# A change to a kernel

A Trainium2 kernel in raw Bass. Each change is traced through the code before it is run; then its result is given, and at the end why.

## The inputs

From the reference program:

~~~python
D_MODEL = 2048
BATCH = 1
SEQ = 256
DEPTH = 1
HEAD_DIM = 64
NSA_WIDTH = D_MODEL // 2
NSA_HEADS = NSA_WIDTH // HEAD_DIM
NSA_KV_HEADS = NSA_HEADS // 4
NSA_KV_WIDTH = NSA_KV_HEADS * HEAD_DIM
CMP_BLOCK = 32
CMP_STRIDE = 16
CMP_HIDDEN = 4 * HEAD_DIM
SEL_BLOCK = 64
SEL_TOPK = 16
WINDOW = 512
Q_BLOCK = 128
SEL_FORCE = 1.0e4
MLSTM_WIDTH = D_MODEL // 4
MLSTM_HEADS = 4
MLSTM_HEAD_DIM = MLSTM_WIDTH // MLSTM_HEADS
MLSTM_CHUNK = 64
MLSTM_CONV = 4
CONV_CHANNELS = D_MODEL // 4
CONV_WIDTH = 31
MIX_WIDTH = NSA_WIDTH + MLSTM_WIDTH + CONV_CHANNELS
IN_SPLITS = (NSA_WIDTH, NSA_KV_WIDTH, NSA_KV_WIDTH, NSA_KV_WIDTH, NSA_KV_WIDTH, NSA_KV_WIDTH, NSA_KV_WIDTH, 3 * NSA_HEADS, MLSTM_WIDTH, MLSTM_WIDTH, MLSTM_WIDTH, MLSTM_WIDTH, MLSTM_HEADS, MLSTM_HEADS, 2 * CONV_CHANNELS)
IN_WIDTH = sum(IN_SPLITS)
N_GROUPS = 4
EXPERTS_PER_GROUP = 8
N_EXPERTS = N_GROUPS * EXPERTS_PER_GROUP
EXPERT_HIDDEN = D_MODEL // 4
TOP_K_INNER = 2
MOE_BLOCK = 128
NORM_EPS = 1e-6
~~~

The reference program's inputs, by name, type and shape:

~~~text
x: float32 [1, 256, 2048]
attn_norm_g: float32 [1, 2048]
w_in: float32 [1, 2048, 5688]
cmp_pos_k: float32 [1, 32, 64]
cmp_w1_k: float32 [1, 2048, 256]
cmp_w2_k: float32 [1, 256, 64]
cmp_pos_v: float32 [1, 32, 64]
cmp_w1_v: float32 [1, 2048, 256]
cmp_w2_v: float32 [1, 256, 64]
nsa_out_g: float32 [1, 1024]
mlstm_conv_w: float32 [1, 4, 1024]
mlstm_conv_b: float32 [1, 1024]
mlstm_i_bias: float32 [1, 4]
mlstm_f_bias: float32 [1, 4]
mlstm_out_g: float32 [1, 512]
conv_w: float32 [1, 31, 512]
conv_b: float32 [1, 512]
conv_ln_g: float32 [1, 512]
conv_ln_b: float32 [1, 512]
w_out: float32 [1, 2048, 2048]
ffn_norm_g: float32 [1, 2048]
router_w_group: float32 [1, 2048, 4]
router_b_group: float32 [1, 4]
router_w_expert: float32 [1, 2048, 32]
router_b_expert: float32 [1, 4, 8]
expert_w_gate: float32 [1, 32, 2048, 512]
expert_w_up: float32 [1, 32, 2048, 512]
expert_w_down: float32 [1, 32, 512, 2048]
final_norm_g: float32 [2048]
~~~

## The kernel

This version passes the check below. Parts that the changes do not touch are left out, as marked.

~~~python
from contextlib import ExitStack
import concourse.bass as bass
import numpy as np
from concourse import mybir
F32 = mybir.dt.float32
I32 = mybir.dt.int32
ALU = mybir.AluOpType
ACT = mybir.ActivationFunctionType
AX = mybir.AxisListType.X
P = 128
T = 256
TT = T // P
D = 2048
DK = D // P
DH = 64
HEADS, GROUPS, HPG = 16, 4, 4
CMP_N, CMP_J = 15, 16
ML_H, ML_D = 4, 128
CT = 4
TAPS, ML_TAPS = 31, 4
EPS, LN_EPS = 1e-6, 1e-5
NEG = -1.0e30
E, EG, EI = 32, 4, 8
SLOTS = 64
RING = 6
QUAD = 4
NQUAD = E // QUAD
CHUNKS = 6
BLOCKS = (2 * T - 1) // SLOTS
# ... lines 30 to 36 left out
SMALL = WIDTH["gate"] + WIDTH["mi"] + WIDTH["mf"]
# ... lines 38 to 67 left out
CHUNK_SLOT = [3, 4, 0, 5, 1, 2]
CHUNK_DMAS = [2, 2, 2, 2, 1, 1]
CHUNK_INC = [16 * n for n in CHUNK_DMAS]
# ... lines 71 to 89 left out
def build(nc, x, attn_norm_g, w_in, cmp_pos_k, cmp_w1_k, cmp_w2_k, cmp_pos_v, cmp_w1_v, cmp_w2_v, nsa_out_g,
# ... lines 91 to 93 left out
    with ExitStack() as ctx:
        def sb(name, shape, dt=F32, stack=ctx):
            return stack.enter_context(nc.sbuf_tensor(name, shape, dt))
        def sem(name):
            return ctx.enter_context(nc.semaphore(name))
        PS = ctx.enter_context(nc.psum_tensor("PS", [P, 8, 512], F32))
        ring = sb("ring", [P, RING, DK, 256])
        x1 = sb("x1", [P, TT, D])
        ident = sb("ident", [P, P])
        ones = sb("ones", [P, P])
        upto = sb("upto", [P, P])
        before = sb("before", [P, P])
        small_c = sb("small_c", [P, 8])
        EPS_C, LN_EPS_C, ONE_C, ZERO_C = (small_c[:, i:i + 1] for i in range(4))
        st = sb("st", [P, 16])
        countdown = sb("countdown", [P, E])
        slot_id = sb("slot_id", [P, SLOTS])
# ... lines 111 to 113 left out
        rout_b = sb("rout_b", [P, EG + E])
# ... lines 115 to 149 left out
        cin = att[:, 0:CT * 286].rearrange("p (c t) -> p c t", c=CT)
        m_in = att[:, 1152:1152 + 8 * 259].rearrange("p (c t) -> p c t", c=8)
        blk = att[:, 1152:1152 + 2 * CMP_J * 60].rearrange("p (b j n) -> p b j n", b=2, j=CMP_J)
        sc = att[:, :].rearrange("p (u h b k) -> p u h b k", u=2, h=HPG, b=2)
        osq = att[:, 0:2048]
        oroot_b = att[:, 2048:4096]
# ... lines 156 to 164 stand in the diff
        Hs = sb("Hs", [P, 512])
        sg = sb("sg", [P, 4, SLOTS])
# ... lines 167 to 172 stand in the diff
        ovt = sb("ovt", [E, 4])
# ... lines 174 to 181 stand in the diff
        w2_loaded = sem("w2_loaded")
        bias_loaded = sem("bias_loaded")
        router_loaded = sem("router_loaded")
        gain_loaded = sem("gain_loaded")
        fing_loaded = sem("fing_loaded")
        w_loaded = [sem(f"w_loaded{s}") for s in range(RING)]
# ... lines 188 to 209 left out
        dve_step = sem("dve_step")
# ... lines 211 to 250 left out
        out_done = sem("out_done")
        out_added = sem("out_added")
        ffn_ssq = sem("ffn_ssq")
        ffn_root = sem("ffn_root")
        xn_ready = sem("xn_ready")
        xn_turned = sem("xn_turned")
        xnT_ready = sem("xnT_ready")
        logits_done = sem("logits_done")
# ... lines 259 to 264 stand in the diff
        blocks_ready = sem("blocks_ready")
# ... lines 266 to 272 stand in the diff
        w_used = [sem(f"w_used{c}") for c in range(CHUNKS)]
        h_saved = sem("h_saved")
        h_turned_e = sem("h_turned_e")
        silu_done = sem("silu_done")
        hid_ready = sem("hid_ready")
        y_saved_a = sem("y_saved_a")
        y_saved_d = sem("y_saved_d")
        sw_filled = sem("sw_filled")
        sw_saved = sem("sw_saved")
        sc_filled = sem("sc_filled")
        sc_added = sem("sc_added")
# ... lines 284 to 305 left out
        def chunk_parts(e, c):
            dst = ring_flat[:, CHUNK_SLOT[c], :]
# ... lines 308 to 314 left out
        slot_total = [0] * RING
# ... lines 316 to 320 left out
        for first, _ in OUT_SLOTS:
# ... lines 322 to 324 left out
        def _(sp):
            for t in range(TT):
                sp.dma_start(x1[:, t, :], x[0, t * P:(t + 1) * P, :]).then_inc(x_loaded, 16)
            sp.wait_ge(par_loaded, 16 * PAR_DMAS)
            for n, name in enumerate(SLABS):
                if n >= RING:
                    sp.wait_ge(unit_done, units_through(n - RING))
                dst = ring[:, n % RING, :, :]
                if name == "small":
                    gate = COL["gate"]
                    ig = COL["mi"]
                    sp.dma_start(dst[:, :, 0:48], w_in_v[:, :, gate:gate + 48]).then_inc(small_loaded, 16)
                    sp.dma_start(dst[:, :, 48:56], w_in_v[:, :, ig:ig + 8]).then_inc(w_loaded[n % RING], 16)
                elif name in w1_v:
                    sp.dma_start(dst, w1_v[name]).then_inc(w_loaded[n % RING], 16)
                else:
                    c = COL[name[:-1]] + 256 * int(name[-1])
                    sp.dma_start(dst, w_in_v[:, :, c:c + 256]).then_inc(w_loaded[n % RING], 16)
            last_use = {n % RING: units_through(n) for n in range(len(SLABS))}
            for m, pair in enumerate(OUT_SLOTS):
# ... lines 345 to 348 left out
                for half, s in enumerate(pair):
                    cols = slice(512 * m + 256 * half, 512 * m + 256 * half + 256)
# ... lines 351 to 358 left out
            for c in range(CHUNKS):
                sp.wait_ge(out_done, TT * [2, 2, 3, 3, 4, 4][c])
                load_chunk(0, c, w_loaded[CHUNK_SLOT[c]])
            looped = (E - 1) // QUAD
            with sp.Fori(0, looped) as q:
                for i in range(1, QUAD + 1):
                    for c in range(CHUNKS):
                        sp.wait_ge(w_used[c], q * QUAD + i)
                        load_chunk(bass.ds(q * QUAD + i, 1), c, w_loaded[CHUNK_SLOT[c]])
            for e in range(looped * QUAD + 1, E):
                for c in range(CHUNKS):
                    sp.wait_ge(w_used[c], e)
                    load_chunk(e, c, w_loaded[CHUNK_SLOT[c]])
            sp.wait_ge(blocks_ready, 2)
            with sp.Fori(0, BLOCKS) as b:
                active = sp.value_load(blk_i[0:1, bass.ds(b + 2 * BLOCKS, 1)], min_val=0, max_val=1)
                e = sp.value_load(blk_i[0:1, bass.ds(b, 1)], min_val=0, max_val=E - 1)
                with sp.If(active > 0):
                    for c in range(CHUNKS):
                        sp.wait_ge(w_used[c], E)
                        load_chunk(bass.ds(e, 1), c, ov_loaded[c])
                    sp.wait_ge(ov_end, b + 1)
                    sp.sem_inc(ov_left, 1)
                with sp.Else():
                    for c in range(CHUNKS):
                        sp.sem_inc(ov_loaded[c], CHUNK_INC[c])
            for t in range(TT):
                sp.wait_ge(fin_ready, t + 1)
                sp.dma_start(out[0, t * P:(t + 1) * P, :], x1[:, t, :]).then_inc(stored, 16)
            sp.wait_ge(stored, 16 * TT)
        @block.gpsimd
        def _(pool):
            done = [0]
            def step(ins):
                done[0] += 1
                ins.then_inc(const_step, 1)
                pool.wait_ge(const_step, done[0])
# ... lines 396 to 409 left out
            triangle(cmask[:, :], 0, NEG, -1, 1)
            for i in range(2):
                step(pool.iota(dist[:, i, :], [[1, P]], base=-P * (1 - i), channel_multiplier=-1,
                               allow_small_or_imprecise_dtypes=True))
            triangle(dist[:, 1, :], 0, NEG, -1, 1)
            for t in range(TT):
                step(pool.iota(dist_c[:, t, :], [[16, 16]], base=31 - P * t, channel_multiplier=-1,
                               allow_small_or_imprecise_dtypes=True))
                triangle(dist_c[:, t, :], P * t - 31, NEG, -16, 1)
            step(pool.memset(dist_c[:, :, CMP_N:16], NEG))
# ... lines 420 to 423 left out
            step(pool.iota(countdown[:, :], [[-1, E]], base=E, channel_multiplier=0,
                           allow_small_or_imprecise_dtypes=True))
            step(pool.iota(slot_id[:, :], [[1, SLOTS]], base=0, channel_multiplier=0,
                           allow_small_or_imprecise_dtypes=True))
            step(pool.iota(row_id[:, :], [[0, 1]], base=0, channel_multiplier=1,
                           allow_small_or_imprecise_dtypes=True))
# ... lines 430 to 435 stand in the diff
            pe.wait_ge(par_loaded, 16 * PAR_DMAS)
            pe.transpose(PS[:, 0, 0:PAR_ROWS], prow[0:PAR_ROWS, :], ident[0:PAR_ROWS, 0:PAR_ROWS])
            pe.transpose(PS[:, 1, 0:TAP_ROWS], trow[0:TAP_ROWS, :], ident[0:TAP_ROWS, 0:TAP_ROWS])\
                .then_inc(par_turned, 1)
            for f in range(8):
# ... lines 441 to 532 left out
            def project(u):
# ... lines 534 to 545 left out
                for k in range(DK):
                    if kind == "rows":
                        cols = SMALL if part == "small" else 256
                        dst, lhs, rhs = b[:, 0:cols], hT[:, k, i * P:(i + 1) * P], w[:, k, 0:cols]
# ... lines 550 to 555 left out
                    elif kind == "hidden":
                        r = 64 * (part == "w1v")
                        dst, lhs, rhs = b[r:r + 60, 0:256], blk[:, r // 64, k, :], w[:, k, :]
                    else:
                        dst, lhs, rhs = b[:, 0:T], w[:, k, i * P:(i + 1) * P], hT[:, k, :]
# ... lines 561 to 626 left out
            def out_part(v, features, first, last):
                m, t = v // TT, v % TT
                a, b = OUT_SLOTS[m]
                pe.wait_ge(w_loaded[a], out_at[m])
# ... lines 631 to 635 left out
                if last:
                    mm.then_inc(out_done, 1)
# ... lines 638 to 645 left out
            def turn_chunk(m):
                pe.wait_ge(out_added, TT * (m + 1))
                for f in range(2):
                    if m == 0:
                        pe.wait_ge(out_added, 4)
# ... lines 651 to 657 left out
            def route_chunk(m):
                pe.wait_ge(xnT_ready, 2 * (m + 1))
                for k in range(4 * m, 4 * m + 4):
                    for t in range(TT):
                        mm = pe.matmul(PS[:, t, 0:EG + E], xnT[:, k, t * P:(t + 1) * P], roww[:, k, :],
                                       start=(k == 0), stop=(k == DK - 1))
                return mm
            everything = list(range(DK))
# ... lines 666 to 674 left out
            route_chunk(1)
            route_chunk(2)
            turn_chunk(3)
            route_chunk(3).then_inc(logits_done, 1)
            pe.wait_ge(picks_ready, 1)
# ... lines 680 to 703 stand in the diff
                    for u in range(2):
                        mm = pe.matmul(PS[64 * u:64 * u + 64, 0, :], XG[:, 4 * c + j, i * SLOTS:(i + 1) * SLOTS],
                                       w[:, u, j, :], start=(c == 0 and j == 0), stop=(c == 3 and j == 3))
                return mm
            def hidden_turn():
                for k in range(4):
                    mm = pe.transpose(PS[:, 1, k * P:(k + 1) * P], Hs[:, k * P:(k + 1) * P], ident[:, :])
                return mm
            def down(c):
                w = ring_flat[:, CHUNK_SLOT[c], :].rearrange("p (j n) -> p j n", j=2)
                for j in range(2):
                    k = 2 * (c - 4) + j
                    for b in range(2):
                        for half in range(2):
                            mm = pe.matmul(PS[64 * half:64 * half + 64, 2 + b, :], hTe[:, k, :],
                                           w[:, j, half * 1024 + b * 512:half * 1024 + (b + 1) * 512],
                                           start=(k == 0), stop=(k == 3))
                return mm
            def scatter(pair, t, cols, rows=P):
                for b in range(2):
                    mm = pe.matmul(PS[:, 4 + b, :], SW[0:rows, pair, t * P:(t + 1) * P],
                                   Y2[0:rows, pair, (2 * cols + b) * 512:(2 * cols + b + 1) * 512],
                                   start=True, stop=True)
                mm.then_inc(sc_filled, 1)
            def turn_weights(rows, pairs):
                for pair in range(pairs):
                    for t in range(TT):
                        mm = pe.transpose(
# ... lines 732 to 774 stand in the diff
                    pe.wait_ge(ov_sel, b + 1)
                    for f in range(8):
                        if f >= 2:
                            pe.wait_ge(ov_act, b * OV_ACT + (f - 1))
                        for k in (2 * f, 2 * f + 1):
                            for t in range(TT):
                                mm = pe.matmul(PS[:, 6 + f % 2, (k % 2) * 256:(k % 2) * 256 + SLOTS],
                                               xn[:, t, k, :], sel[:, t, 0, :], start=(t == 0), stop=(t == TT - 1))
                        mm.then_inc(ov_pe, 1)
                    for t in range(TT):
                        if t == 0:
                            pe.wait_ge(ov_act, b * OV_ACT + 7)
                        mm = pe.transpose(PS[:, 6, t * P:(t + 1) * P],
                                          selw[:, t, 0:2, :].rearrange("p a b -> p (a b)"), ident[:, :])
                    mm.then_inc(ov_pe, 1)
                    pe.wait_ge(ov_act, b * OV_ACT + 8)
                    for c in range(4):
                        pe.wait_ge(ov_loaded[c], b * CHUNK_INC[c] + CHUNK_INC[c])
                        mm = gate_up(0, c)
                    mm.then_inc(ov_pe, 1)
                    pe.wait_ge(ov_act, b * OV_ACT + 10)
                    hidden_turn().then_inc(ov_pe, 1)
                    pe.wait_ge(ov_dve, b * OV_DVE + 1)
                    for c in range(4, 6):
                        pe.wait_ge(ov_loaded[c], b * CHUNK_INC[c] + CHUNK_INC[c])
# ... lines 800 to 802 left out
                    for i in range(4):
                        t, cols = i // 2, i % 2
# ... lines 805 to 812 left out
                    pe.sem_inc(ov_left, 1)
                with pe.Else():
                    pe.sem_inc(ov_pe, OV_PE)
        @block.scalar
        def _(act):
            def load_rows(dst, src, done=par_loaded):
                act.dma_start(dst, src).then_inc(done, 16)
# ... lines 820 to 837 left out
            def step(ins):
                act_n[0] += 1
                ins.then_inc(act_step, 1)
                act.wait_ge(act_step, act_n[0])
# ... lines 842 to 922 left out
            def save_unit(u):
# ... lines 924 to 926 left out
                if part == "cg":
                    dst, f = cgs[:, c, :], ACT.Sigmoid
                elif part == "ca":
                    dst = cin[:, c, TAPS - 1:]
                elif part in ("mq", "mk"):
                    dst = m_in[:, c + 4 * (part == "mk"), ML_TAPS - 1:]
# ... lines 933 to 936 left out
                elif part == "mv":
                    dst = mv[:, i, s * 256:(s + 1) * 256]
                elif part == "mo":
                    dst, f = mo[:, i, s * 256:(s + 1) * 256], ACT.Sigmoid
                elif part in ("kc", "vc"):
                    dst = kcv[:, i + 2 * (part == "vc"), :]
                elif part in ("ks", "kw"):
                    c0 = 16 + P * (part == "kw")
                    dst = keys[:, i, c0:c0 + 384].rearrange("d (t k) -> d t k", k=P)[:, ::2, :]
                    b = b.rearrange("d (t k) -> d t k", t=TT)
                elif part in ("vs", "vw"):
                    dst = vals[:, int(part == "vw"), i, :]
                elif part == "q":
                    dst, scale = nsa_q[:, 4 * s + i, :], DH ** -0.5
                else:
                    r = 64 * (part == "w1v")
                    dst, b, f = hid[r:r + 60, 0:256], b[r:r + 60], ACT.Silu
# ... lines 954 to 1013 left out
            for v in range(4 * TT):
# ... lines 1015 to 1020 left out
                act.wait_ge(out_added, v + 1)
                act.activation(att[:, v * 512:(v + 1) * 512], x1[:, t, m * 512:(m + 1) * 512], ACT.Square,
                               bias=ZERO_C, accum_out=ssq[:, t, m:m + 1]).then_inc(ffn_ssq, 1)
            act.wait_ge(ffn_summed, 1)
            act.activation(st[:, 8:10], st[:, 6:8], ACT.Sqrt, bias=EPS_C, scale=1.0 / D).then_inc(ffn_root, 1)
            copy_chunk(3)
# ... lines 1027 to 1040 stand in the diff
                    act.wait_ge(g_filled, q * 8 + (f + 1))
                    save_gather(f, QUAD * SLOTS)
                for i in range(QUAD):
                    act.wait_ge(w_used[3], q * QUAD + (i + 1))
                    act.activation(Hs[:, :], PS[:, 0, :], ACT.Copy).then_inc(h_saved, 1)
                    act.wait_ge(h_turned_e, q * QUAD + (i + 1))
                    act.wait_ge(hid_ready, q * QUAD + (i + 1))
                    act.activation(sg[:, :, :], HT[:, :, 0:SLOTS], ACT.Silu, bias=ZERO_C).then_inc(silu_done, 1)
                    act.wait_ge(w_used[5], q * QUAD + (i + 1))
                    r = 64 * (i % 2)
                    act.activation(Y2[r:r + 64, i // 2, 0:1024],
                                   PS[0:64, 2:4, :].rearrange("p a b -> p (a b)"), ACT.Copy).then_inc(y_saved_a, 1)
                    if i == 1:
# ... lines 1054 to 1059 stand in the diff
                    for f in range(8):
                        act.wait_ge(ov_pe, b * OV_PE + (f + 1))
                        save_gather(f, SLOTS)
                    act.wait_ge(ov_pe, b * OV_PE + 9)
                    act.activation(SW[0:64, 0, :], PS[0:64, 6, 0:T], ACT.Copy).then_inc(ov_act, 1)
                    act.wait_ge(ov_pe, b * OV_PE + 10)
                    act.activation(Hs[:, :], PS[:, 0, :], ACT.Copy).then_inc(ov_act, 1)
                    act.wait_ge(ov_pe, b * OV_PE + 11)
                    act.activation(sg[:, :, :], HT[:, :, 0:SLOTS], ACT.Silu, bias=ZERO_C).then_inc(ov_act, 1)
                    act.wait_ge(ov_pe, b * OV_PE + 12)
                    for half in range(2):
                        act.activation(Y2[0:64, 0, 1024 * half:1024 * (half + 1)],
# ... lines 1072 to 1074 left out
                    act.sem_inc(ov_left, 1)
                with act.Else():
                    act.sem_inc(ov_act, OV_ACT)
            act.wait_ge(ov_end, BLOCKS)
# ... lines 1079 to 1081 left out
            act.activation(st[:, 12:14], st[:, 10:12], ACT.Sqrt, bias=EPS_C, scale=1.0 / D).then_inc(fin_root, 1)
        @block.vector
        def _(dve):
            dve_n = [0]
            def step(ins):
                dve_n[0] += 1
                ins.then_inc(dve_step, 1)
                dve.wait_ge(dve_step, dve_n[0])
# ... lines 1090 to 1096 left out
            for t in range(TT):
                dve.tensor_scalar(hn[:, t, :], x1[:, t, :], st[:, 4 + t:5 + t], None, ALU.mult).then_inc(hn_ready, 1)
# ... lines 1099 to 1105 left out
            for j in range(TAPS):
                for c in range(CT):
                    src, w = cin[:, c, j:j + T], taps[:, j * CT + c:j * CT + c + 1]
                    if j == 0:
                        ins = dve.tensor_scalar(cacc[:, c, :], src, w, col("conv_b", c), ALU.mult, ALU.add)
                    else:
                        dve.wait_ge(conv_step, CT * (j - 1) + c + 1)
                        ins = dve.scalar_tensor_tensor(out=cacc[:, c, :], in0=src, scalar=w, in1=cacc[:, c, :],
                                                       op0=ALU.mult, op1=ALU.add)
                    ins.then_inc(conv_step, 1)
            dve.wait_ge(unit_saved, units_with("mk"))
            for j in range(ML_TAPS):
                for c in range(8):
                    src = m_in[:, c, j:j + T]
                    w = col("mconv_w", 8 * j + c)
                    if j == 0:
                        ins = dve.tensor_scalar(mqk[:, c, :], src, w, col("mconv_b", c), ALU.mult, ALU.add)
                    else:
                        dve.wait_ge(mconv_step, 8 * (j - 1) + c + 1)
                        ins = dve.scalar_tensor_tensor(out=mqk[:, c, :], in0=src, scalar=w, in1=mqk[:, c, :],
                                                       op0=ALU.mult, op1=ALU.add)
                    ins.then_inc(mconv_step, 1)
# ... lines 1128 to 1148 left out
            for t in range(TT):
                ins = dve.tensor_tensor(diag[:, t, :].rearrange("p (h s) -> p h s", h=ML_H),
# ... lines 1151 to 1158 left out
            for b in range(2):
                for g in range(GROUPS):
                    for half in range(2):
                        r = 64 * (g % 2)
                        base = kcv[r:r + 64, 2 * b + g // 2, :]
                        src = bass.AP(base.tensor, base.offset + half, [list(base.ap[0]), [2, CMP_J], [16, CMP_N]])
                        step(dve.tensor_copy(blk[64 * half:64 * half + 64, b, :, g * CMP_N:(g + 1) * CMP_N], src))
            for b, name in enumerate(("pos_k", "pos_v")):
                pos = par[:, PAR[name]:PAR[name] + CMP_J].unsqueeze(2).broadcast_to([P, CMP_J, 60])
                ins = dve.tensor_tensor(blk[:, b, :, :], blk[:, b, :, :], pos, ALU.add)
# ... lines 1169 to 1182 left out
            for h in range(ML_H):
                dve.wait_ge(qk_done, h + 1)
                dve.wait_ge(decay_ready, 2 * (h + 1))
                flat = gmb[:, h, :, :].rearrange("p a b -> p (a b)")
# ... lines 1187 to 1199 left out
            def biases(a):
# ... lines 1201 to 1204 left out
                for i in range(HPG):
                    slope = SLOPES[(2 * p + g) * HPG + i]
                    for part in range(t + 1):
# ... lines 1208 to 1214 left out
                        dve.scalar_tensor_tensor(out=sc[:, u, i, :, part * P:(part + 1) * P], in0=d, scalar=slope,
                                                 in1=b[:, off:off + 256].rearrange("p (a b) -> p a b", a=2),
                                                 op0=ALU.mult, op1=ALU.add).then_inc(biased, 1)
# ... lines 1218 to 1223 left out
            def gated(a):
# ... lines 1225 to 1232 left out
                for i in range(HPG):
                    for br in range(2):
                        s = sc[:, u, i, br, 0:w]
                        ins = dve.tensor_scalar(s, s, rs[:, u, 2, i, 1 + br:2 + br], None, ALU.mult)
                s = sc_c[:, u, :, :]
                dve.tensor_tensor(s, s, rs[:, u, 2, :, 0:1].broadcast_to([P, HPG, 16]), ALU.mult).then_inc(p_ready, 1)
# ... lines 1239 to 1261 left out
            dve.tensor_reduce(ml[:, 10, :, :], sq, AX, ALU.add).then_inc(hm_sq, 1)
# ... lines 1263 to 1273 left out
            dve.tensor_tensor(mo_v, mo_v, ml[:, 11, :, :].unsqueeze(3).broadcast_to([P, TT, ML_H, P]), ALU.mult)\
                .then_inc(hm_norm, 1)
            dve.wait_ge(router_loaded, 16 * ROUTER_DMAS)
            dve.tensor_tensor(roww[:, :, :], roww[:, :, :],
                              ffn_gc[:, :, :].rearrange("p c j -> p (c j)").unsqueeze(2)
                              .broadcast_to([P, DK, EG + E]), ALU.mult).then_inc(roww_ready, 1)
            for v in range(4 * TT):
                m, t = v // TT, v % TT
# ... lines 1282 to 1311 stand in the diff
                step(dve.tensor_reduce(rt[:, top, :], scores_, AX, ALU.max))
                step(dve.tensor_tensor(one, scores_, wide(top, n), ALU.is_equal))
                step(dve.tensor_tensor(one, one, low.unsqueeze(1).broadcast_to([P, TT, n]), ALU.mult))
                step(dve.tensor_reduce(rt[:, 15, :], one, AX, ALU.max))
# ... lines 1316 to 1331 stand in the diff
            step(dve.tensor_scalar(rt[:, 5, :], rt[:, 10, :], 1.0, None, ALU.add))
# ... lines 1333 to 1390 stand in the diff
                    add_scattered(i % 2, 0, sc_added)
                    dve.wait_ge(silu_done, q * QUAD + (i + 1))
                    dve.tensor_tensor(hTe[:, :, :], HT[:, :, SLOTS:2 * SLOTS], sg[:, :, :], ALU.mult)\
                        .then_inc(hid_ready, 1)
                    dve.wait_ge(sc_filled, q * 8 + (2 * i + 2))
                    add_scattered(i % 2, 1, sc_added)
                    dve.wait_ge(w_used[5], q * QUAD + (i + 1))
                    r = 64 * (i % 2)
                    dve.tensor_copy(Y2[r:r + 64, i // 2, 1024:2048],
                                    PS[64:128, 2:4, :].rearrange("p a b -> p (a b)")).then_inc(y_saved_d, 1)
# ... lines 1401 to 1406 stand in the diff
                    add_scattered(t, cols, sc_added)
            dve.wait_ge(sc_added, 8 * NQUAD + 5)
            with dve.Fori(0, BLOCKS) as b:
                active = dve.value_load(blk_i[0:1, bass.ds(b + 2 * BLOCKS, 1)], min_val=0, max_val=1)
                e = dve.value_load(blk_i[0:1, bass.ds(b, 1)], min_val=0, max_val=E - 1)
                with dve.If(active > 0):
                    for t in range(TT):
                        dve.scalar_tensor_tensor(out=sel[:, t, 0, :], in0=slot_id[:, :],
                                                 scalar=blk_f[:, bass.ds(b + BLOCKS, 1)],
                                                 in1=rank[:, t, bass.ds(e, 1)].broadcast_to([P, SLOTS]),
                                                 op0=ALU.add, op1=ALU.is_equal).then_inc(ov_step, 1)
                    dve.wait_ge(ov_step, b * TT + TT)
                    for t in range(TT):
                        ins = dve.tensor_tensor(selw[:, t, 0, :], sel[:, t, 0, :],
                                                wgt[:, t, bass.ds(e, 1)].broadcast_to([P, SLOTS]), ALU.mult)
                    ins.then_inc(ov_sel, 1)
                    dve.wait_ge(ov_act, b * OV_ACT + 11)
                    dve.tensor_tensor(hTe[:, :, :], HT[:, :, SLOTS:2 * SLOTS], sg[:, :, :], ALU.mult)\
                        .then_inc(ov_dve, 1)
                    for i in range(4):
                        dve.wait_ge(ov_pe, b * OV_PE + (13 + i))
                        y = x1[:, i // 2, (i % 2) * 1024:(i % 2 + 1) * 1024]
                        dve.tensor_tensor(y, PS[:, OV_BANK[i]:OV_BANK[i] + 2, :].rearrange("p a b -> p (a b)"), y,
                                          ALU.add).then_inc(ov_dve, 1)
                    dve.wait_ge(ov_dve, b * OV_DVE + OV_DVE)
                    dve.sem_inc(ov_end, 1)
                with dve.Else():
                    dve.sem_inc(ov_dve, OV_DVE)
                    dve.sem_inc(ov_sel, 1)
                    dve.sem_inc(ov_step, TT)
                    dve.sem_inc(ov_end, 1)
# ... lines 1438 to 1440 left out
            for t in range(TT):
                dve.scalar_tensor_tensor(out=x1[:, t, :], in0=x1[:, t, :], scalar=st[:, 12 + t:13 + t],
                                         in1=fin_g[:, :], op0=ALU.mult, op1=ALU.mult).then_inc(fin_ready, 1)
# ... lines 1444 to 1466 left out
~~~

## The check

Each version is built for the chip and then run in the instruction-level simulator with its race detector on. The run must end, and the outputs must be finite and agree with the reference within bounds. A version can fail by a data race, a semaphore race, a deadlock, NaN or inf, wrong values, a read of memory that it has not written, or a refusal by the build. The simulator fills memory that was never written with NaN and refuses most reads of bytes that still belong to an earlier tile.

## Change 1, to the kernel above

~~~diff
--- before.py
+++ after.py
@@ -156,9 +156,9 @@
         sc_c = mb("sc_c", [P, 2, HPG, 16])
         rs = mb("rs", [P, 2, 3, HPG, 3])
         mixer.close()
+        Y2 = sb("Y2", [P, 2, D])
+        XG = sb("XG", [P, DK, QUAD * SLOTS])
         xn = sb("xn", [P, TT, DK, P])
-        XG = sb("XG", [P, DK, QUAD * SLOTS])
-        Y2 = sb("Y2", [P, 2, D])
         sel = sb("sel", [P, TT, QUAD, SLOTS])
         selw = sb("selw", [P, TT, QUAD, SLOTS])
         SW = sb("SW", [P, 2, T])
@@ -167,6 +167,7 @@
         hTe = sb("hTe", [P, 4, SLOTS])
         fin_g = sb("fin_g", [P, D])
         ro = sb("ro", [P, 12, TT, E])
+        lg = sb("lg", [P, TT, EG + E])
         rt = sb("rt", [P, 16, TT])
         rank = sb("rank", [P, TT, E + QUAD])
         wgt = sb("wgt", [P, TT, E + QUAD])
@@ -174,8 +175,8 @@
         own = sb("own", [E, 3, BLOCKS])
         blk_f = sb("blk_f", [P, 3 * BLOCKS])
         blk_i = sb("blk_i", [1, 3 * BLOCKS], I32)
+        slot_1 = sb("slot_1", [P, SLOTS])
         xnT = XG
-        ffn_g = Y2[:, 0, :]
         x_loaded = sem("x_loaded")
         par_loaded = sem("par_loaded")
         small_loaded = sem("small_loaded")
@@ -259,6 +260,7 @@
         route_max = sem("route_max")
         route_exp = sem("route_exp")
         picks_ready = sem("picks_ready")
+        counted = sem("counted")
         ranks_done = sem("ranks_done")
         blocks_step = sem("blocks_step")
         blocks_pe = sem("blocks_pe")
@@ -266,7 +268,7 @@
         roww_ready = sem("roww_ready")
         ffn_summed = sem("ffn_summed")
         zeroed = sem("zeroed")
-        sel_made = sem("sel_made")
+        selw_ready = sem("selw_ready")
         sel_ready = sem("sel_ready")
         g_filled = sem("g_filled")
         g_saved = sem("g_saved")
@@ -430,6 +432,13 @@
             step(pool.memset(keys[:, :, CMP_N:16], 0.0))
             step(pool.memset(cin[:, :, 0:TAPS - 1], 0.0))
             pool.memset(m_in[:, :, 0:ML_TAPS - 1], 0.0).then_inc(consts_ready, 1)
+            pool.wait_ge(out_done, 4 * TT)
+            step(pool.iota(slot_1[:, :], [[1, SLOTS]], base=1, channel_multiplier=0,
+                           allow_small_or_imprecise_dtypes=True))
+            step(pool.memset(rank[:, :, E:], 0.0))
+            step(pool.memset(wgt[:, :, E:], 0.0))
+            step(pool.memset(SW[:, 1, :], 0.0))
+            pool.memset(Y2[:, 1, :], 0.0).then_inc(zeroed, 1)
         @block.tensor
         def _(pe):
             pe.wait_ge(consts_ready, 1)
@@ -680,24 +689,26 @@
             A = ro[:, 0, :, :]
             pe.matmul(PS[:, 5, 0:E], before[:, :], A[:, 0, :], start=True, stop=True)
             pe.matmul(PS[:, 5, 64:64 + E], ones[:, :], A[:, 0, :], start=True, stop=False)
-            pe.matmul(PS[:, 5, 64:64 + E], before[:, :], A[:, 1, :], start=False, stop=True)
-            pe.matmul(PS[0:E, 6, 0:1], A[:, 0, :], ones[:, 0:1], start=True, stop=False)
-            pe.matmul(PS[0:E, 6, 0:1], A[:, 1, :], ones[:, 0:1], start=False, stop=True).then_inc(ranks_done, 1)
-            pe.wait_ge(blocks_step, 3)
-            pe.matmul(PS[0:E, 7, 0:1], before[0:E, 0:E], ovt[:, 1:2], start=True, stop=True).then_inc(blocks_pe, 1)
-            pe.wait_ge(blocks_step, 10)
-            pe.matmul(PS[:, 6, 64:64 + 3 * BLOCKS], ones[0:E, :], own[:, :, :].rearrange("e a b -> e (a b)"),
-                      start=True, stop=True).then_inc(blocks_pe, 1)
-            def gather(n, w0, width, saved0):
-                for f in range(8):
-                    if f >= 2:
-                        pe.wait_ge(n, saved0 + (f - 1))
-                    for k in (2 * f, 2 * f + 1):
-                        for t in range(TT):
-                            mm = pe.matmul(PS[:, 6 + f % 2, (k % 2) * 256:(k % 2) * 256 + width],
-                                           xn[:, t, k, :], sel[:, t, :, :].rearrange("p a b -> p (a b)")[:, 0:width],
-                                           start=(t == 0), stop=(t == TT - 1))
-                    mm.then_inc(g_filled, 1)
+            pe.matmul(PS[:, 5, 64:64 + E], before[:, :], A[:, 1, :], start=False, stop=True).then_inc(ranks_done, 1)
+            pe.matmul(PS[0:E, 2, 0:1], A[:, 0, :], ones[:, 0:1], start=True, stop=False)
+            pe.matmul(PS[0:E, 2, 0:1], A[:, 1, :], ones[:, 0:1], start=False, stop=True).then_inc(counted, 1)
+            def block_starts():
+                pe.wait_ge(blocks_step, 3)
+                pe.matmul(PS[0:E, 3, 0:1], before[0:E, 0:E], ovt[:, 1:2], start=True, stop=True)\
+                    .then_inc(blocks_pe, 1)
+            def block_lists():
+                pe.wait_ge(blocks_step, 11)
+                pe.matmul(PS[:, 4, 0:3 * BLOCKS], ones[0:E, :], own[:, :, :].rearrange("e a b -> e (a b)"),
+                          start=True, stop=True).then_inc(blocks_pe, 1)
+            def gather(f, saved):
+                if f >= 2:
+                    pe.wait_ge(g_saved, saved + (f - 1))
+                for k in (2 * f, 2 * f + 1):
+                    for t in range(TT):
+                        mm = pe.matmul(PS[:, 6 + f % 2, (k % 2) * 256:(k % 2) * 256 + QUAD * SLOTS], xn[:, t, k, :],
+                                       sel[:, t, :, :].rearrange("p a b -> p (a b)"),
+                                       start=(t == 0), stop=(t == TT - 1))
+                mm.then_inc(g_filled, 1)
             def gate_up(i, c):
                 w = ring_flat[:, CHUNK_SLOT[c], :].rearrange("p (u j n) -> p u j n", u=2, j=4)
                 for j in range(4):
@@ -732,43 +743,75 @@
                             PS[0:rows, 6, pair * T + t * P:pair * T + (t + 1) * P],
                             selw[:, t, :, :].rearrange("p a b -> p (a b)")[:, pair * P:pair * P + rows], ident[:, :])
                 mm.then_inc(sw_filled, 1)
-            pe.wait_ge(zeroed, 1)
-            pe.wait_ge(blocks_ready, 2)
-            with pe.Fori(0, NQUAD) as q:
-                pe.wait_ge(sel_ready, q + 1)
-                gather(g_saved, 0, QUAD * SLOTS, q * 8)
-                pe.wait_ge(g_saved, q * 8 + 8)
-                for i in range(QUAD):
-                    for c in range(4):
-                        pe.wait_ge(w_loaded[CHUNK_SLOT[c]],
-                                   q * (QUAD * CHUNK_INC[c]) + ((i + 1) * CHUNK_INC[c] + slot_total[CHUNK_SLOT[c]]))
-                        gate_up(i, c).then_inc(w_used[c], 1)
-                    pair, t = (i // 2 + 1) % 2, i % 2
-                    if t == 0:
-                        pe.wait_ge(y_saved_a, q * QUAD + (i + 1))
-                        pe.wait_ge(y_saved_d, q * QUAD + (i + 1))
-                    pe.wait_ge(sc_added, q * 8 + (2 * i + 1))
-                    scatter(pair, t, 0)
-                    pe.wait_ge(h_saved, q * QUAD + (i + 1))
-                    hidden_turn().then_inc(h_turned_e, 1)
-                    pe.wait_ge(sc_added, q * 8 + (2 * i + 2))
-                    scatter(pair, t, 1)
-                    pe.wait_ge(hid_ready, q * QUAD + (i + 2))
+            def chunk_here(q, i, c):
+                pe.wait_ge(w_loaded[CHUNK_SLOT[c]],
+                           q * (QUAD * CHUNK_INC[c]) + ((i + 1) * CHUNK_INC[c] + slot_total[CHUNK_SLOT[c]]))
+            def first_gate_up(q, c):
+                pe.wait_ge(g_saved, q * 8 + (2 * c + 2))
+                chunk_here(q, 0, c)
+                gate_up(0, c).then_inc(w_used[c], 1)
+            def after_gate_up(q, i):
+                pair, t = (i // 2 + 1) % 2, i % 2
+                if t == 0:
                     pe.wait_ge(y_saved_a, q * QUAD + (i + 1))
                     pe.wait_ge(y_saved_d, q * QUAD + (i + 1))
-                    for c in range(4, 6):
-                        pe.wait_ge(w_loaded[CHUNK_SLOT[c]],
-                                   q * (QUAD * CHUNK_INC[c]) + ((i + 1) * CHUNK_INC[c] + slot_total[CHUNK_SLOT[c]]))
-                        down(c).then_inc(w_used[c], 1)
-                    if i == 1:
-                        turn_weights(P, 2)
-                        pe.wait_ge(sw_saved, q + 1)
+                pe.wait_ge(sc_added, q * 8 + (2 * i + 1))
+                scatter(pair, t, 0)
+                pe.wait_ge(h_saved, q * QUAD + (i + 1))
+                hidden_turn().then_inc(h_turned_e, 1)
+                pe.wait_ge(sc_added, q * 8 + (2 * i + 2))
+                scatter(pair, t, 1)
+                pe.wait_ge(hid_ready, q * QUAD + (i + 2))
+                pe.wait_ge(y_saved_a, q * QUAD + (i + 1))
+                pe.wait_ge(y_saved_d, q * QUAD + (i + 1))
+                for c in range(4, 6):
+                    chunk_here(q, i, c)
+                    down(c).then_inc(w_used[c], 1)
+                if i == 1:
+                    pe.wait_ge(selw_ready, q + 1)
+                    turn_weights(P, 2)
+                    pe.wait_ge(sw_saved, q + 1)
+            def rest_of_quad(q):
+                after_gate_up(q, 0)
+                for i in range(1, QUAD):
+                    for c in range(4):
+                        chunk_here(q, i, c)
+                        gate_up(i, c).then_inc(w_used[c], 1)
+                    after_gate_up(q, i)
+            pe.wait_ge(sel_ready, TT)
+            gather(0, 0)
+            gather(1, 0)
+            block_starts()
+            gather(2, 0)
+            gather(3, 0)
+            block_lists()
+            first_gate_up(0, 0)
+            gather(4, 0)
+            gather(5, 0)
+            first_gate_up(0, 1)
+            gather(6, 0)
+            gather(7, 0)
+            first_gate_up(0, 2)
+            first_gate_up(0, 3)
+            pe.wait_ge(zeroed, 1)
+            rest_of_quad(0)
+            with pe.Fori(1, NQUAD) as q:
+                pe.wait_ge(sel_ready, q * TT + TT)
+                for f in range(4):
+                    gather(f, q * 8)
+                for c in range(4):
+                    first_gate_up(q, c)
+                    if c < 2:
+                        gather(4 + 2 * c, q * 8)
+                        gather(5 + 2 * c, q * 8)
+                rest_of_quad(q)
             pe.wait_ge(y_saved_a, E + 1)
             pe.wait_ge(y_saved_d, E + 1)
             for t in range(TT):
                 for cols in range(2):
                     pe.wait_ge(sc_added, 8 * NQUAD + 2 * t + cols + 1)
                     scatter(1, t, cols)
+            pe.wait_ge(blocks_ready, 2)
             with pe.Fori(0, BLOCKS) as b:
                 active = pe.value_load(blk_i[0:1, bass.ds(b + 2 * BLOCKS, 1)], min_val=0, max_val=1)
                 with pe.If(active > 0):
@@ -1027,14 +1070,13 @@
             act.wait_ge(route_max, 1)
             act.activation(rt[:, 10, :], rt[:, 9, :], ACT.Exp, bias=ZERO_C).then_inc(route_exp, 1)
             act.activation(ro[:, 7, :, 0:EG], ro[:, 6, :, 0:EG], ACT.Exp, bias=ZERO_C).then_inc(route_exp, 1)
-            act.wait_ge(xn_ready, TT)
+            act.wait_ge(xn_ready, 4 * TT)
             load_rows(fin_g[:, :], final_norm_g.partition_broadcast(P), fing_loaded)
             def save_gather(f, width):
                 act.activation(XG[:, 2 * f:2 * f + 2, 0:width],
                                PS[:, 6 + f % 2, :].rearrange("p (k n) -> p k n", k=2)[:, :, 0:width],
                                ACT.Copy).then_inc(g_saved if width > SLOTS else ov_act, 1)
             HT = PS[:, 1, :].rearrange("p (k n) -> p k n", k=4)
-            act.wait_ge(blocks_ready, 2)
             act.sem_inc(y_saved_a, 1)
             with act.Fori(0, NQUAD) as q:
                 for f in range(8):
@@ -1054,6 +1096,7 @@
                         act.wait_ge(sw_filled, q + 1)
                         act.activation(SW[:, :, :], PS[:, 6, :].rearrange("p (a b) -> p a b", a=2), ACT.Copy)\
                             .then_inc(sw_saved, 1)
+            act.wait_ge(blocks_ready, 2)
             with act.Fori(0, BLOCKS) as b:
                 active = act.value_load(blk_i[0:1, bass.ds(b + 2 * BLOCKS, 1)], min_val=0, max_val=1)
                 with act.If(active > 0):
@@ -1282,30 +1325,27 @@
                 dve.wait_ge(out_done, v + 1)
                 y = x1[:, t, m * 512:(m + 1) * 512]
                 dve.tensor_tensor(y, PS[:, v, :], y, ALU.add).then_inc(out_added, 1)
+                if v == 0:
+                    dve.wait_ge(gain_loaded, 16)
+                dve.wait_ge(out_added, v + 1)
+                dve.tensor_tensor(xn[:, t, 4 * m:4 * m + 4, :].rearrange("t j p -> t p j"),
+                                  y.rearrange("t (p j) -> t p j", j=4),
+                                  fin_g[:, m * 512:(m + 1) * 512].rearrange("t (p j) -> t p j", j=4), ALU.mult)\
+                    .then_inc(xn_ready, 1)
             dve.wait_ge(ffn_ssq, 4 * TT)
             dve.tensor_reduce(st[:, 6:8], ssq[:, :, :], AX, ALU.add).then_inc(ffn_summed, 1)
-            dve.wait_ge(gain_loaded, 16)
             dve.wait_ge(ffn_root, 1)
             step(dve.reciprocal(st[:, 8:10], st[:, 8:10]))
+            dve.wait_ge(xn_ready, 4 * TT)
             for t in range(TT):
-                for c in range(4):
-                    ins = dve.scalar_tensor_tensor(
-                        out=xn[:, t, 4 * c:4 * c + 4, :].rearrange("t j p -> t p j"),
-                        in0=x1[:, t, c * 512:(c + 1) * 512].rearrange("t (p j) -> t p j", j=4),
-                        scalar=st[:, 8 + t:9 + t],
-                        in1=fin_g[:, c * 512:(c + 1) * 512].rearrange("t (p j) -> t p j", j=4),
-                        op0=ALU.mult, op1=ALU.mult)
-                ins.then_inc(xn_ready, 1)
-            dve.memset(SW[:, 1, :], 0.0)
-            dve.memset(Y2[:, 1, :], 0.0).then_inc(zeroed, 1)
-            step(dve.memset(rank[:, :, E:], -1.0))
-            step(dve.memset(wgt[:, :, E:], 0.0))
+                flat = xn[:, t, :, :].rearrange("p k n -> p (k n)")
+                step(dve.tensor_scalar(flat, flat, st[:, 8 + t:9 + t], None, ALU.mult))
             dve.wait_ge(logits_done, 1)
-            Lg, Le = ro[:, 8, :, 0:EG], ro[:, 1, :, :]
-            for t in range(TT):
-                for dst, c0, c1 in ((Lg, 0, EG), (Le, EG, EG + E)):
-                    step(dve.scalar_tensor_tensor(out=dst[:, t, :], in0=PS[:, t, c0:c1], scalar=st[:, 8 + t:9 + t],
-                                                  in1=rout_b[:, c0:c1], op0=ALU.mult, op1=ALU.add))
+            step(dve.tensor_tensor(lg[:, :, :], PS[:, 0:TT, 0:EG + E],
+                                   st[:, 8:10].unsqueeze(2).broadcast_to([P, TT, EG + E]), ALU.mult))
+            step(dve.tensor_tensor(lg[:, :, :], lg[:, :, :],
+                                   rout_b[:, :].unsqueeze(1).broadcast_to([P, TT, EG + E]), ALU.add))
+            Lg, Le = lg[:, :, 0:EG], ro[:, 1, :, :]
             def wide(v, n):
                 return rt[:, v, :].unsqueeze(2).broadcast_to([P, TT, n])
             def pick(one, scores_, top, n, low):
@@ -1316,16 +1356,51 @@
                 step(dve.tensor_tensor(one, one, wide(15, n), ALU.is_equal))
             og = ro[:, 9, :, 0:EG]
             pick(og, Lg, 0, EG, countdown[:, 0:EG])
-            step(dve.tensor_tensor(ro[:, 6, :, 0:EG], Lg, wide(0, EG), ALU.subtract))
-            step(dve.tensor_scalar(og, og, -NEG, NEG, ALU.mult, ALU.add))
-            for t in range(TT):
-                e4 = Le[:, t, :].rearrange("p (g e) -> p g e", g=EG)
-                step(dve.tensor_tensor(e4, e4, og[:, t, :].unsqueeze(2).broadcast_to([P, EG, EI]), ALU.add))
+            step(dve.tensor_scalar(ro[:, 11, :, 0:EG], og, -NEG, NEG, ALU.mult, ALU.add))
+            step(dve.tensor_tensor(Le.rearrange("p t (g e) -> p t g e", g=EG),
+                                   lg[:, :, EG:EG + E].rearrange("p t (g e) -> p t g e", g=EG),
+                                   ro[:, 11, :, 0:EG].unsqueeze(3).broadcast_to([P, TT, EG, EI]), ALU.add))
             one1, one2, rest = ro[:, 2, :, :], ro[:, 3, :, :], ro[:, 4, :, :]
             pick(one1, Le, 1, E, countdown[:, :])
             step(dve.scalar_tensor_tensor(out=rest, in0=one1, scalar=3 * NEG, in1=Le, op0=ALU.mult, op1=ALU.add))
             pick(one2, rest, 2, E, countdown[:, :])
+            A = ro[:, 0, :, :]
+            dve.tensor_tensor(A, one1, one2, ALU.add).then_inc(picks_ready, 1)
+            step(dve.tensor_tensor(ro[:, 6, :, 0:EG], Lg, wide(0, EG), ALU.subtract))
             dve.tensor_tensor(rt[:, 9, :], rt[:, 2, :], rt[:, 1, :], ALU.subtract).then_inc(route_max, 1)
+            dve.wait_ge(ranks_done, 1)
+            rk = PS[:, 5, 0:128].rearrange("p (t n) -> p t n", t=TT)[:, :, 0:E]
+            step(dve.scalar_tensor_tensor(out=rank[:, :, 0:E], in0=rk, scalar=1.0, in1=A, op0=ALU.add, op1=ALU.mult))
+            HT = PS[:, 1, :].rearrange("p (k n) -> p k n", k=4)
+            def add_scattered(t, cols, done):
+                y = x1[:, t, cols * 1024:(cols + 1) * 1024]
+                dve.tensor_tensor(y, PS[:, 4:6, :].rearrange("p a b -> p (a b)"), y, ALU.add).then_inc(done, 1)
+            def select(first, count):
+                for t in range(TT):
+                    dve.tensor_tensor(sel[:, t, :, :], slot_1[:, :].unsqueeze(1).broadcast_to([P, QUAD, SLOTS]),
+                                      rank[:, t, bass.ds(first, QUAD)].unsqueeze(2).broadcast_to([P, QUAD, SLOTS]),
+                                      ALU.is_equal).then_inc(sel_ready, 1)
+            def weigh(first, count):
+                dve.wait_ge(sel_ready, count * TT + TT)
+                for t in range(TT):
+                    ins = dve.tensor_tensor(
+                        selw[:, t, :, :], sel[:, t, :, :],
+                        wgt[:, t, bass.ds(first, QUAD)].unsqueeze(2).broadcast_to([P, QUAD, SLOTS]), ALU.mult)
+                ins.then_inc(selw_ready, 1)
+            dve.wait_ge(zeroed, 1)
+            select(0, 0)
+            made = [0]
+            def listed(ins):
+                made[0] += 1
+                ins.then_inc(blocks_step, 1)
+                dve.wait_ge(blocks_step, made[0])
+            n_tok, more, first, end = (ovt[:, i:i + 1] for i in range(4))
+            dve.wait_ge(counted, 1)
+            count_c = PS[0:E, 2, 0:1]
+            listed(dve.tensor_scalar(more, count_c, float(SLOTS), None, ALU.is_gt))
+            for r in (2, 3):
+                listed(dve.scalar_tensor_tensor(out=more, in0=count_c, scalar=float(r * SLOTS), in1=more,
+                                                op0=ALU.is_gt, op1=ALU.add))
             dve.wait_ge(route_exp, 2)
             step(dve.tensor_reduce(rt[:, 3, :], ro[:, 7, :, 0:EG], AX, ALU.add))
             step(dve.reciprocal(rt[:, 4, :], rt[:, 3, :]))
@@ -1333,58 +1408,27 @@
             step(dve.reciprocal(rt[:, 6, :], rt[:, 5, :]))
             step(dve.tensor_tensor(rt[:, 7, :], rt[:, 4, :], rt[:, 6, :], ALU.mult))
             step(dve.tensor_tensor(rt[:, 8, :], rt[:, 7, :], rt[:, 10, :], ALU.mult))
-            A = ro[:, 0, :, :]
-            dve.tensor_tensor(A, one1, one2, ALU.add).then_inc(picks_ready, 1)
             step(dve.tensor_tensor(ro[:, 5, :, :], one1, wide(7, E), ALU.mult))
             step(dve.tensor_tensor(ro[:, 10, :, :], one2, wide(8, E), ALU.mult))
             step(dve.tensor_tensor(wgt[:, :, 0:E], ro[:, 5, :, :], ro[:, 10, :, :], ALU.add))
-            dve.wait_ge(ranks_done, 1)
-            rk = PS[:, 5, 0:128].rearrange("p (t n) -> p t n", t=TT)[:, :, 0:E]
-            step(dve.scalar_tensor_tensor(out=rank[:, :, 0:E], in0=rk, scalar=1.0, in1=A, op0=ALU.add, op1=ALU.mult))
-            step(dve.tensor_scalar(rank[:, :, 0:E], rank[:, :, 0:E], -1.0, None, ALU.add))
-            HT = PS[:, 1, :].rearrange("p (k n) -> p k n", k=4)
-            def add_scattered(t, cols, done):
-                y = x1[:, t, cols * 1024:(cols + 1) * 1024]
-                dve.tensor_tensor(y, PS[:, 4:6, :].rearrange("p a b -> p (a b)"), y, ALU.add).then_inc(done, 1)
-            def select(first, count):
-                for t in range(TT):
-                    dve.tensor_tensor(sel[:, t, :, :], slot_id[:, :].unsqueeze(1).broadcast_to([P, QUAD, SLOTS]),
-                                      rank[:, t, bass.ds(first, QUAD)].unsqueeze(2).broadcast_to([P, QUAD, SLOTS]),
-                                      ALU.is_equal).then_inc(sel_made, 1)
-                dve.wait_ge(sel_made, count * TT + TT)
-                for t in range(TT):
-                    ins = dve.tensor_tensor(
-                        selw[:, t, :, :], sel[:, t, :, :],
-                        wgt[:, t, bass.ds(first, QUAD)].unsqueeze(2).broadcast_to([P, QUAD, SLOTS]), ALU.mult)
-                ins.then_inc(sel_ready, 1)
-            select(0, 0)
-            made = [0]
-            def listed(ins):
-                made[0] += 1
-                ins.then_inc(blocks_step, 1)
-                dve.wait_ge(blocks_step, made[0])
-            n_tok, more, first, end = (ovt[:, i:i + 1] for i in range(4))
-            listed(dve.tensor_scalar(more, PS[0:E, 6, 0:1], float(SLOTS), None, ALU.is_gt))
-            for r in (2, 3):
-                listed(dve.scalar_tensor_tensor(out=more, in0=PS[0:E, 6, 0:1], scalar=float(r * SLOTS), in1=more,
-                                                op0=ALU.is_gt, op1=ALU.add))
+            weigh(0, 0)
             dve.wait_ge(blocks_pe, 1)
             number = slot_id[0:E, 0:BLOCKS]
-            listed(dve.tensor_copy(first, PS[0:E, 7, 0:1]))
+            listed(dve.tensor_copy(first, PS[0:E, 3, 0:1]))
             listed(dve.tensor_tensor(end, first, more, ALU.add))
             listed(dve.tensor_scalar(own[:, 0, :], number, first, None, ALU.is_ge))
             listed(dve.scalar_tensor_tensor(out=own[:, 2, :], in0=number, scalar=end, in1=own[:, 0, :],
                                             op0=ALU.is_lt, op1=ALU.mult))
             listed(dve.tensor_scalar(own[:, 1, :], number, first, 1.0, ALU.subtract, ALU.add))
-            listed(dve.scalar_tensor_tensor(out=own[:, 1, :], in0=own[:, 1, :], scalar=float(SLOTS),
-                                            in1=own[:, 2, :], op0=ALU.mult, op1=ALU.mult))
+            listed(dve.tensor_scalar(own[:, 1, :], own[:, 1, :], float(SLOTS), 1.0, ALU.mult, ALU.add))
+            listed(dve.tensor_tensor(own[:, 1, :], own[:, 1, :], own[:, 2, :], ALU.mult))
             listed(dve.tensor_scalar(own[:, 0, :], own[:, 2, :], row_id[:, :], None, ALU.mult))
             dve.wait_ge(blocks_pe, 2)
-            dve.tensor_copy(blk_f[:, :], PS[:, 6, 64:64 + 3 * BLOCKS]).then_inc(blocks_ready, 1)
-            dve.tensor_copy(blk_i[:, :], PS[0:1, 6, 64:64 + 3 * BLOCKS]).then_inc(blocks_ready, 1)
+            dve.tensor_copy(blk_f[:, :], PS[:, 4, 0:3 * BLOCKS]).then_inc(blocks_ready, 1)
+            dve.tensor_copy(blk_i[:, :], PS[0:1, 4, 0:3 * BLOCKS]).then_inc(blocks_ready, 1)
             dve.wait_ge(blocks_ready, 2)
-            for counted in (y_saved_d, sc_added, hid_ready):
-                dve.sem_inc(counted, 1)
+            for counter in (y_saved_d, sc_added, hid_ready):
+                dve.sem_inc(counter, 1)
             with dve.Fori(0, NQUAD) as q:
                 for i in range(QUAD):
                     dve.wait_ge(sc_filled, q * 8 + (2 * i + 1))
@@ -1401,6 +1445,7 @@
                     if i == 2:
                         dve.wait_ge(sw_filled, q + 1)
                         select(q * QUAD + QUAD, q + 1)
+                        weigh(q * QUAD + QUAD, q + 1)
             for t in range(TT):
                 for cols in range(2):
                     dve.wait_ge(sc_filled, 8 * NQUAD + 2 * t + cols + 1)
~~~

### Trace

1. The diff in order.
- Allocation after `mixer.close()`: `Y2` and `XG` come before `xn`. New `lg`, [P,2,36], and `slot_1`, [P,64]. The alias `ffn_g` goes.
- Semaphores: `counted` and `selw_ready` are new, and `sel_made` goes.
- gpsimd: after `out_done` 8, fills `slot_1`, the tails of `rank` and `wgt`, `SW[:,1]` and `Y2[:,1]`, then increments `zeroed`.
- PE: counts go to bank 2, starts to bank 3, lists to bank 4. Gathers are interleaved with gate_up, quad 0 is peeled off, and `blocks_ready` is waited on later.
- ACT: `xn_ready` threshold is 8, and `blocks_ready` moves behind the quad loop.
- DVE: `xn` is formed inside the v loop and scaled later. Logits are batched, ranks are one-based, and select is split from weigh.

2. Layout. `Y2`, `XG` and `xn` are each 2·2048·4, 16·256·4 and 2·16·128·4 = 16384 B. So `XG` keeps its place and `xn` and `Y2` swap. Growth is 288 + 256 B; the total cannot be formed.

3. Early write of `xn`. Does the v=0 write at offset 32–48 KiB of the reused region hit a live mixer buffer? PE may still read out_part features, and ACT writes its squares into `att[:, v * 512:...]`. The mixer allocations are left out, so this stays open. The swap moves `xn` away from its old place, and no printed line shows an overlap.

4. gpsimd fills. `pool.wait_ge(out_done, 4 * TT)` covers all PE reads of features. ACT's square for v=7 waits for `out_added` 8, which can come after the fills begin. The fills collide only if `att` lies under `Y2[:,1]`, `SW`, `rank`, `wgt` or `slot_1`; where `att` is allocated is not printed. Every earlier fill passes through `step`, which waits on `const_step`, so `zeroed` covers all five. DVE waits for `zeroed` before `select(0, 0)`, PE before the first scatter. That scatter has i=0, pair=(0+1)%2=1, and reads `SW[:,1]` and `Y2[:,1]`, both zero.

5. The v loop. `dve.wait_ge(out_added, v + 1)` comes before y is read again, so the DVE read-after-write that the Trainium skill's Vector page warns about is covered. The gain is waited for at v=0. The line issuing that load is left out, so a circular wait cannot be shown. Chunk m uses local feature 4p+j into `xn[:, t, 4m+j, p]`, as before. There are 8 increments; DVE waits for 8, then scales with `step`. ACT overwrites `fin_g` only after `xn_ready` 8, when every gain read is done.

6. Logits. `PS[:, 0:TT, 0:36]` is the only PSUM input, with `st[:, 8:10]` broadcast; the result is [P,2,36]. The bias is added after a `step`. `Lg` is a view of `lg`. The mask goes to `ro[:, 11]`, the last of 12 rows. `Le` is completely written before pick reads it. `ro[:, 6]` is stepped before `route_max`, so ACT's exponentials read finished data.

7. Ranks. `(before + 1) * A` gives 0 for unpicked tokens and 1, 2, … for picked ones. `slot_1` is 1..64, so 0 never matches and rank 65 misses. The tail, rank 0, gives no selection for the q=7 prefetch at columns 32..35. Does overflow agree? For number = first: 0+1 = 1, ·64 + 1 = 65; `slot_id` 0 + 65 meets rank 65. The next block starts at 129. Inactive entries are multiplied by `own[:, 2]`. The values match the new base.

8. Step counts for `blocks_step`: three for `more`, then copy 4, end 5, own0 6, own2 7, own1 8, 9 and 10, own0 11. PE's thresholds 3 and 11 are met exactly.

9. PSUM banks at the start. DVE reads bank 5 after `ranks_done` while PE writes bank 2. DVE reads bank 2 after `counted`, while PE gathers into 6 and 7. Bank 3 is read by the copy that is step 4; PE's next write there is `down`, behind `block_lists` waiting for 11. Bank 4 is read by two copies; the next PE write is scatter, behind `sc_added` 1, which DVE gives only after `blocks_ready` 2. The PSUM page asks for guarding by bank, and each of these is guarded.

10. Does the start deadlock? PE does gather 0 and 1 once `sel_ready` is 2, and that needs ranks and `zeroed` only. `block_starts` needs step 3, which needs `counted`, already issued. DVE then waits for `route_exp` 2; ACT waits only for `route_max`, issued before the ranks. Gather 2 needs `g_saved` 1, and ACT no longer waits for `blocks_ready` before its saves. Lists then need step 11, which needs `blocks_pe` 1. The chain advances.

11. Quad 0. Gathers 4 and 5 need saves 3 and 4; 6 and 7 need 5 and 6. `first_gate_up(0, c)` waits for 2c+2, and XG rows 4c..4c+3 are exactly saves f=2c and 2c+1. Bank 0 accumulates across the interleaving, while gathers use only 6 and 7, so its bits survive.

12. Trip q=3. `sel_ready` must be 8: four selects of two each have been issued, the last at q=2, i=2. Gather 0 reuses bank 6 after `g_saved` 24 and `sw_saved` 3, both waited for earlier. c=0 waits for 26 and then gathers 4, 5; c=1 waits for 28, then 6, 7; c=2 for 30; c=3 for 32. ACT overwrites XG only after new `g_filled` increments, which follow the previous quad's matmuls in PE order. At q=7 the thresholds are 16 and, for saves, up to 64.

13. Select and weigh. At i=2, DVE waits for `sw_filled` q+1, so PE has finished with `sel` and `selw`; that turn waited for `selw_ready` q+1, so the old weigh has finished reading `sel`. `weigh` waits for (q+1)·2+2 `sel_ready` increments before reading `sel`. `weigh(0, 0)` follows the stepped `wgt`, and the `wgt` tail precedes `zeroed`. No stale value gets in.

14. Seeds and late waits. `sc_added`, `hid_ready` and `y_saved_d` each get 1 from DVE, `y_saved_a` 1 from ACT, as the thresholds expect. PE and ACT each wait for `blocks_ready` 2 before `value_load` of `blk_i`. The renamed loop variable `counter` leaves the `counted` semaphore visible.

15. Weighing. Arithmetic, thresholds and banks agree on every printed line. The riskiest access is the early write of `xn`, with the gpsimd fill of `Y2[:,1]` against ACT's squares second. For PE's reads the latter is closed by `pool.wait_ge(out_done, 4 * TT)`; for `att` and for early `xn` the closing allocation is not printed. A data race over reused mixer space would be the likely failure. The forecast is a pass.

Verdict before the run: it passes the check (chance of passing: 73 in 100).

### Result

The version passed the check. It also gave the right result on a Trainium2 chip.

## Why change 1 passed

A near version failed with a data race:

~~~text
PsumBankConflict: PSUM bank conflict (core 0): DVE READ(PS) and the earlier PE WRITE(PS) both use PSUM bank 5, partitions 0-31, and nothing orders them: the earlier instruction is PE instruction #1406 and engine DVE is only synchronized with PE instructions through #1404.
Prior Instruction I-2266 :  PE Matmult out=[dt.float32@PS_set+2688:[[4096, 32], [1, 1]]] in=[dt.float32@ones_set:[[128, 128], [1, 1]], dt.float32@ro_set+32:[[768, 128], [1, 32]]] start_tensor_calc=False stop_tensor_calc=True tile_size=(128, 32) tile_position=(0, 0)  update:S[counted]++1
[cut]
~~~

From that version to this one (the hunks that bear on the fault; 3 others are left out):

~~~diff
--- before.py
+++ after.py
@@ -691,13 +691,13 @@
             pe.matmul(PS[:, 5, 64:64 + E], ones[:, :], A[:, 0, :], start=True, stop=False)
             pe.matmul(PS[:, 5, 64:64 + E], before[:, :], A[:, 1, :], start=False, stop=True).then_inc(ranks_done, 1)
-            pe.matmul(PS[0:E, 5, 128:129], A[:, 0, :], ones[:, 0:1], start=True, stop=False)
-            pe.matmul(PS[0:E, 5, 128:129], A[:, 1, :], ones[:, 0:1], start=False, stop=True).then_inc(counted, 1)
+            pe.matmul(PS[0:E, 2, 0:1], A[:, 0, :], ones[:, 0:1], start=True, stop=False)
+            pe.matmul(PS[0:E, 2, 0:1], A[:, 1, :], ones[:, 0:1], start=False, stop=True).then_inc(counted, 1)
             def block_starts():
                 pe.wait_ge(blocks_step, 3)
-                pe.matmul(PS[0:E, 5, 132:133], before[0:E, 0:E], ovt[:, 1:2], start=True, stop=True)\
+                pe.matmul(PS[0:E, 3, 0:1], before[0:E, 0:E], ovt[:, 1:2], start=True, stop=True)\
                     .then_inc(blocks_pe, 1)
             def block_lists():
                 pe.wait_ge(blocks_step, 11)
-                pe.matmul(PS[:, 5, 192:192 + 3 * BLOCKS], ones[0:E, :], own[:, :, :].rearrange("e a b -> e (a b)"),
+                pe.matmul(PS[:, 4, 0:3 * BLOCKS], ones[0:E, :], own[:, :, :].rearrange("e a b -> e (a b)"),
                           start=True, stop=True).then_inc(blocks_pe, 1)
             def gather(f, saved):
@@ -1396,5 +1397,5 @@
             n_tok, more, first, end = (ovt[:, i:i + 1] for i in range(4))
             dve.wait_ge(counted, 1)
-            count_c = PS[0:E, 5, 128:129]
+            count_c = PS[0:E, 2, 0:1]
             listed(dve.tensor_scalar(more, count_c, float(SLOTS), None, ALU.is_gt))
             for r in (2, 3):
~~~

The weak place is the DVE read of the ranks. It waits only for `dve.wait_ge(ranks_done, 1)`, and PE issues two more matmuls, the counts, right behind the one carrying `ranks_done`. In this version they go to another bank, `PS[0:E, 2, 0:1]`, while `rk` reads `PS[:, 5, 0:128]`. The near version put them in `PS[0:E, 5, 128:129]`.

Its message names a DVE read against a PE write in bank 5, partitions 0-31. The write is PE #1406, which increments `counted`, and DVE is synchronized only through #1404. Two instructions back from #1406 is the matmul with `ranks_done`. The DVE read is likely the one building `rank`, since the cut message does not print it. The columns are disjoint, but the rule is per bank and quadrant. The message states it, and the Trainium skill's PSUM page says a TensorE write overlapping a VectorE read there raises an error, disjoint columns included.

The count reads here wait for `counted`, and PE's next write to bank 5 is the first scatter. That scatter stands behind `sc_added` 1, which DVE gives only after `blocks_ready` 2.

The trace in hindsight. Step 9 decided it: "DVE reads bank 5 after `ranks_done` while PE writes bank 2" is exactly the separation the near version lacked.

Step 3 is false in "the v=0 write at offset 32–48 KiB". That span is all of `xn`; v=0 writes `xn[:, 0, 0:4, :]`, 512 floats, so 2 KiB from offset 32 KiB.

Steps 3, 4 and 15 left the early `xn` writes and the gpsimd fills open because the mixer allocations are left out. The passing run reported no race for either. Step 2 left the space total open, and the build accepted it. Step 15 ranked those doubts above the bank separation. The thresholds in steps 8, 10, 11, 12 and 13 recount correctly.

To carry over. When matmuls are queued behind the one that carries the semaphore a Vector read of PSUM waits for, and PE does not first wait for that read, check that they write another bank or other quadrants. Disjoint columns of one bank do not separate them.
